# A change to a kernel

A Trainium2 kernel in Tile. Each change is traced through the code before it is run; then its result is given, and at the end why.

## The reference

~~~python
import numpy as np
def setup_inputs():
    num_nodes, in_features, out_features = 4096, 64, 64
    num_edges = 50000
    n_heads = 4
    return {
        "x": np.random.randn(num_nodes, in_features).astype(np.float32),
        "edge_index": np.random.randint(0, num_nodes, (2, num_edges)).astype(np.int32),
        "weight": np.random.randn(n_heads, in_features, out_features).astype(np.float32) * 0.02,
        "att_src": np.random.randn(n_heads, out_features).astype(np.float32) * 0.02,
        "att_dst": np.random.randn(n_heads, out_features).astype(np.float32) * 0.02,
    }
def reference(x: np.ndarray, edge_index: np.ndarray, weight: np.ndarray,
              att_src: np.ndarray, att_dst: np.ndarray) -> np.ndarray:
    num_nodes, in_features = x.shape
    n_heads, _, out_features = weight.shape
    x_proj = np.zeros((n_heads, num_nodes, out_features), dtype=np.float32)
    for h in range(n_heads):
        x_proj[h] = x @ weight[h]
    src_nodes = edge_index[0]
    dst_nodes = edge_index[1]
    num_edges = len(src_nodes)
    edge_scores = np.zeros((n_heads, num_edges), dtype=np.float32)
    for h in range(n_heads):
        src_att = np.sum(x_proj[h, src_nodes] * att_src[h], axis=-1)
        dst_att = np.sum(x_proj[h, dst_nodes] * att_dst[h], axis=-1)
        edge_scores[h] = src_att + dst_att
    edge_scores = np.where(edge_scores > 0, edge_scores, 0.2 * edge_scores)
    output = np.zeros((n_heads, num_nodes, out_features), dtype=np.float32)
    for h in range(n_heads):
        for i in range(num_edges):
            dst = dst_nodes[i]
            src = src_nodes[i]
            output[h, dst] += np.exp(edge_scores[h, i]) * x_proj[h, src]
    for h in range(n_heads):
        for dst in range(num_nodes):
            edges_to_dst = np.where(dst_nodes == dst)[0]
            if len(edges_to_dst) > 0:
                total = np.sum(np.exp(edge_scores[h, edges_to_dst]))
                output[h, dst] /= (total + 1e-8)
    return output.transpose(1, 0, 2).reshape(num_nodes, -1).astype(np.float32)
import numpy as _np_drawn
_drawn = setup_inputs
def setup_inputs():
    _np_drawn.random.seed(189195722)
    return _drawn()
~~~

## The kernel

This version passes the check below. Parts that the changes do not touch are left out, as marked.

~~~python
import dataclasses
from contextlib import ExitStack
import numpy as np
import concourse.bass as bass
import concourse.tile as tile
from concourse import mybir
from concourse._compat import with_exitstack
from concourse.masks import make_identity
P = 128
ALPHA = 0.2
F32 = mybir.dt.float32
BF16 = mybir.dt.bfloat16
I32 = mybir.dt.int32
OP = mybir.AluOpType
ACTF = mybir.ActivationFunctionType
AX = mybir.AxisListType.X
PSUM = bass.MemoryType.PSUM
L = 512
RUN = 8
NR = P // RUN
RL = RUN * L
RUN1 = 4
SETS = RUN // RUN1 * 2
W1 = L // SETS
W2 = 128
BD = 128
FINE = 2
SOON = 13
WARM = 26
EARLY = 12
REST = 2
LATER = 34
KPAD = float(1 << 24)
LOW = 80
HIGH = 24
BLOCK = 1 << 15
HALF = 1 << 14
FIELD = ~0x7F80
def av(a, off, *dims):
    return dataclasses.replace(a, offset=a.offset + off, ap=[list(a.ap[0])] + [list(d) for d in dims])
@with_exitstack
def kernel_body(ctx: ExitStack, tc: tile.TileContext, x: bass.AP, edge_index: bass.AP,
                         weight: bass.AP, att_src: bass.AP, att_dst: bass.AP, out: bass.AP):
    nc = tc.nc
    V, S, G, T = nc.vector, nc.scalar, nc.gpsimd, nc.tensor
    N, Din = x.shape
    H, _, Dout = weight.shape
    E = edge_index.shape[1]
    NB = N // P
    ND = -(-N // BD)
    NI = -(-ND // 8)
    SG = N // NR
    C = H * Dout
    CW = C + H
    XC = Din + H
    assert (N, Din, H, Dout) == (4096, 64, 4, 64)
    E0, rem = divmod(E, P)
    EL = E0 + (rem > 0)
# ... lines 59 to 61 left out
    skey1 = nc.dram_tensor("gat_sorted1", (1, P * L + W1), F32).ap()
    skey2 = nc.dram_tensor("gat_sorted2", (1, P * L + W2), I32).ap()
    bin_dram = nc.dram_tensor("gat_bins", (8 * NI, NR, 2, W2), BF16).ap()
    cst = ctx.enter_context(tc.tile_pool(name="cst", bufs=1))
    order = ExitStack()
    order.enter_context(tc.manual_schedule())
    eS = cst.tile([P, EL, 2], I32)
    eD = cst.tile([P, EL, 2], I32)
    EH = EL // 2
# ... lines 71 to 79 left out
    pidx = cst.tile([P, 1], I32)
    G.iota(pidx[:], pattern=[[1, 1]], base=0, channel_multiplier=1)
    io = cst.tile([P, P], I32)
    G.iota(io[:], pattern=[[1, P]], base=0, channel_multiplier=0)
    ident = cst.tile([P, P], F32)
    make_identity(nc, ident[:])
    def bits(name, shift, mask):
        i = cst.tile([P, 1], I32, name=f"{name}_i")
        f = cst.tile([P, 1], F32, name=f"{name}_f")
        V.tensor_scalar(out=i[:], in0=pidx[:], scalar1=shift, scalar2=mask, op0=OP.logical_shift_right,
                        op1=OP.bitwise_and)
        G.tensor_copy(out=f[:], in_=i[:])
        return f
# ... lines 93 to 95 left out
        G.tensor_scalar(out=f[:], in0=f[:], scalar1=-2.0, scalar2=1.0, op0=OP.mult, op1=OP.add)
        sj.append(f)
    sig4 = cst.tile([P, 1], F32)
    G.tensor_tensor(out=sig4[:], in0=sj[0][:], in1=sj[1][:], op=OP.mult)
    sig8 = cst.tile([P, 1], F32)
    G.tensor_tensor(out=sig8[:], in0=sig4[:], in1=sj[2][:], op=OP.mult)
    ioF = cst.tile([P, P], F32)
    V.tensor_copy(out=ioF[:], in_=io[:])
    nb1 = cst.tile([P, NR + 1], F32)
    V.tensor_scalar(out=nb1[:], in0=ioF[:, 0:NR + 1], scalar1=-float(SG), scalar2=0.5, op0=OP.mult, op1=OP.add)
# ... lines 106 to 112 left out
    mid = cst.tile([P, 2], F32)
    V.memset(mid[:, 0:1], 0.5 - N // 2)
    V.memset(mid[:, 1:2], upper)
    eps = cst.tile([P, 1], F32)
    G.memset(eps[:], 1e-8)
    ones = cst.tile([P, 1], F32)
    G.memset(ones[:], 1.0)
    goff = cst.tile([P, 1], F32)
    G.tensor_scalar(out=goff[:], in0=p8[:], scalar1=-float(SG * N), scalar2=None, op0=OP.mult)
    nb2 = cst.tile([P, ND + 1], F32)
    G.tensor_scalar(out=nb2[:], in0=ioF[:, 0:ND + 1], scalar1=-float(BD * SG), scalar2=-float(N * SG), op0=OP.mult,
                    op1=OP.max)
    G.tensor_scalar(out=nb2[:], in0=nb2[:], scalar1=0.5, scalar2=None, op0=OP.add)
    pF = cst.tile([P, 2], F32)
    G.tensor_copy(out=pF[:, 0:1], in_=pidx[:])
    G.tensor_scalar(out=pF[:, 1:2], in0=pF[:, 0:1], scalar1=float(P), scalar2=None, op0=OP.add)
    off1 = cst.tile([P, SETS], F32)
    for i in range(SETS):
        G.tensor_scalar(out=off1[:, i:i + 1], in0=pm8[:], scalar1=float(RUN1 * L), scalar2=float(8 * i * RUN1 * L),
                        op0=OP.mult, op1=OP.add)
    off2 = cst.tile([P, 1], F32)
    G.tensor_scalar(out=off2[:], in0=pm16[:], scalar1=float(RL), scalar2=None, op0=OP.mult)
    boff = cst.tile([P, NI], F32)
    pg = cst.tile([P, 1], F32)
    G.tensor_scalar(out=pg[:], in0=pm16[:], scalar1=-float(N * SG), scalar2=None, op0=OP.mult)
    for i in range(NI):
        G.tensor_scalar(out=boff[:, i:i + 1], in0=p16[:], scalar1=-float(BLOCK), scalar2=-float(8 * i * BLOCK),
                        op0=OP.mult, op1=OP.add)
        G.tensor_tensor(out=boff[:, i:i + 1], in0=boff[:, i:i + 1], in1=pg[:], op=OP.add)
    m16 = cst.tile([P, 16], F32)
    G.tensor_scalar(out=m16[:], in0=ioF[:, 0:16], scalar1=p8[:, 0:1], scalar2=None, op0=OP.is_equal)
    m8 = cst.tile([P, 8], F32)
    G.tensor_scalar(out=m8[:], in0=ioF[:, 0:8], scalar1=p16[:, 0:1], scalar2=None, op0=OP.is_equal)
    sel1 = cst.tile([P, SETS, P], F32)
    for i in range(SETS):
        G.tensor_scalar(out=sel1[:, i, :], in0=av(ioF[:], 8 * i, [0, 16], [1, 8]), scalar1=p4[:, 0:1], scalar2=None,
                        op0=OP.is_equal)
    sel2 = cst.tile([P, P], F32)
    G.tensor_scalar(out=sel2[:], in0=av(ioF[:], 0, [0, 8], [1, 16]), scalar1=p8[:, 0:1], scalar2=None,
                    op0=OP.is_equal)
    pad = cst.tile([1, W1], F32)
    G.memset(pad[:], KPAD)
    nc.gpsimd.dma_start(out=skey1[0:1, P * L:P * L + W1], in_=pad[:])
    padi = cst.tile([1, W2], I32)
    G.tensor_copy(out=padi[:], in_=pad[:, 0:W2])
    nc.gpsimd.dma_start(out=skey2[0:1, P * L:P * L + W2], in_=padi[:])
    identb = cst.tile([P, P], BF16)
    xa = cst.tile([P, NB, XC], BF16)
    AB = P + H
    adb = cst.tile([P, ND, AB], BF16)
    Wbd = cst.tile([P, 2, P], F32)
    wi1 = cst.tile([P, SETS], I32)
    ws1 = cst.tile([P, SETS], F32)
    we1 = cst.tile([P, SETS], F32)
    ws2 = cst.tile([P, NI], F32)
    we2 = cst.tile([P, NI], F32)
    over = cst.tile([1, 1], I32)
    long = cst.tile([P, 1], F32)
    most = cst.tile([1, 2], I32)
    class Sorter:
        def __init__(self, pool):
            self.a = [None, *(pool.tile([P, L], F32, name=n) for n in ("sA", "sB", "sZ", "sY"))]
        def begin(self, first):
            self.a[0] = first
            self.cur = 0
        def step(self, ring=4):
            s = self.a[self.cur]
            self.cur = self.cur % ring + 1
            return s, self.a[self.cur]
        def half(self, j, to=None):
            s, d = self.step()
            d = to or d
            h = 1 << j
            for o, op in ((0, OP.min), (h, OP.max)):
                V.tensor_tensor(out=av(d[:], o, [2 * h, L // (2 * h)], [1, h]),
                                in0=av(s[:], 0, [2 * h, L // (2 * h)], [1, h]),
                                in1=av(s[:], h, [2 * h, L // (2 * h)], [1, h]), op=op)
        def apart(self, j, width=L, cut=L // 2, right=False, at=0, mirror=False, opposed=False, ring=4, to=None):
# ... lines 191 to 202 left out
            for (o, *dims), op in ((parts[0], OP.min), (whole, OP.max), (parts[1], OP.min)):
# ... lines 204 to 213 left out
                if opposed:
                    V.scalar_tensor_tensor(out=out, in0=in1, scalar=-1.0, in1=in0, op0=OP.mult, op1=op)
                else:
                    V.tensor_tensor(out=out, in0=in0, in1=in1, op=op)
        def pairs(self, alone):
            k = 8
            was = self.cur
            for at in (0, L // 2):
                self.cur = was
                self.apart(k - 1, L // 2, at=at, mirror=True)
                for j in range(k - 2, k - 1 - alone, -1):
                    self.apart(j, L // 2, L // 4, True, at)
            for j in range(k - 1 - alone, -1, -1):
                self.apart(j)
        def rows(self, first, n=L):
            w8 = -(-n // 8) * 8
            w128 = n // 128 * 128 if n % 128 <= 8 else L
            for k in range(first, 10):
                w = w8 if k <= 3 else w128 if k <= 7 else L
                if k <= 7:
                    for j in range(k - 1, -1, -1):
                        self.apart(j, w, 256 if k == 7 else 192, mirror=j == k - 1, ring=3)
                        if k == 4 and j == 2 and w < w8:
                            V.tensor_copy(out=self.a[1][:, w:w8], in_=self.a[3][:, w:w8])
                else:
                    self.apart(k - 1, w, mirror=True)
                    for j in range(k - 2, -1, -1):
                        self.apart(j, w if j > 6 else w128 if j > 2 else w8, right=k == 9)
                if k == 7:
                    assert self.cur == 1
        def turn(self, parts):
            s, d = self.step()
            w = L // parts
            for i in reversed(range(parts)):
                V.transpose(out=d[:, i * w:(i + 1) * w], in_=s[:, i * w:(i + 1) * w])
        def runs(self, size, then, to=None, fine=0, between=()):
            sig, levels = (sig4, 2) if size == 4 else (sig8, 3)
            s, z = self.step()
            y = self.step()[1]
# ... lines 253 to 273 left out
            for j in range(8, fine - 1, -1):
                if todo:
                    self.half(j, to=to if j == fine else None)
                    todo.pop(0)(self.a[self.cur])
                else:
                    self.apart(j, right=True, to=to if j == fine else None)
            assert not todo
            return to or self.a[self.cur]
    def store(skey, t):
        nc.sync.dma_start(out=skey[0, 0:P * L].rearrange("(p e) -> p e", p=P), in_=t[:])
    def below(pool, v, n, nbnd, nt, room):
        sgn = pool.tile([P, room + 1], F32, name="sgn")
        G.memset(sgn[:, 0:1], float(n))
        junk = pool.tile([P, n], F32, name="junk")
        todo = [lambda b=b: S.activation(out=junk[:], in_=v, func=ACTF.Sign, bias=nbnd[:, b:b + 1], scale=1.0,
                                         accum_out=sgn[:, b:b + 1]) for b in range(1, nt + 1)]
        if room > nt:
            todo.append(lambda: S.copy(out=sgn[:, nt + 1:room + 1], in_=av(sgn[:], nt, [0, room - nt])))
        return sgn, todo
    def counts(pp, sgn, nt, sels):
        ps = pp.tile([P, len(sels), nt + 1], F32, name="cnt_ps")
        for i, sel in enumerate(sels):
            T.matmul(out=ps[:, i, :], lhsT=sel, rhs=sgn[:], start=(i == 0), stop=True, skip_group_check=True)
        return ps
    def bounds(pool, ps):
        cnt = pool.tile([P, SETS, NR + 1], F32, name="cnt")
        pick = [pool.tile([P, SETS, NR], F32, name=f"pick{o}") for o in range(2)]
        sum = [pool.tile([P, SETS], F32, name=f"sum{o}") for o in range(2)]
        sides = (ws1, we1)
        steps = [lambda: V.tensor_scalar(out=cnt[:], in0=ps[:], scalar1=-0.5, scalar2=RUN1 * EL / 2, op0=OP.mult,
                                         op1=OP.add)]
        for f in (lambda o: V.tensor_tensor(out=pick[o][:], in0=cnt[:, :, o:o + NR],
                                            in1=av(m16[:], 0, [0, SETS], [1, NR]), op=OP.mult),
                  lambda o: V.tensor_reduce(out=sum[o][:], in_=pick[o][:], axis=AX, op=OP.add),
                  lambda o: V.tensor_tensor(out=sides[o][:], in0=sum[o][:], in1=off1[:], op=OP.add)):
            steps += [lambda f=f, o=o: f(o) for o in range(2)]
        steps.insert(-1, lambda: V.tensor_copy(out=wi1[:], in_=ws1[:]))
        for f in steps:
            f()
    class Stretches:
        def __init__(self, pool):
            self.cnt = pool.tile([P, 8 * NI + 1], F32, name="cnt")
            self.pick = [pool.tile([P, NI, 8], F32, name=f"pick{o}") for o in range(2)]
            self.sum = [pool.tile([P, NI], F32, name=f"sum{o}") for o in range(2)]
            self.at = [pool.tile([P, NI], I32, name=f"at{o}") for o in range(2)]
            self.to = [pool.tile([P, NI], I32, name=f"to{o}") for o in range(2)]
        def count(self):
            V.tensor_scalar(out=self.cnt[:], in0=self.ps[:, 0, :], scalar1=-0.5, scalar2=RUN * L / 2, op0=OP.mult,
                            op1=OP.add)
        def steps(self, o):
            up = o * ((1 << FINE) - 1)
            return (lambda: V.tensor_tensor(out=self.pick[o][:], in0=av(self.cnt[:], o, [8, NI], [1, 8]),
                                            in1=av(m8[:], 0, [0, NI], [1, 8]), op=OP.mult),
                    lambda: V.tensor_reduce(out=self.sum[o][:], in_=self.pick[o][:], axis=AX, op=OP.add),
                    lambda: V.tensor_scalar(out=self.at[o][:], in0=self.sum[o][:], scalar1=off2[:, 0:1],
                                            scalar2=float(up), op0=OP.add, op1=OP.add),
                    lambda: V.tensor_scalar(out=self.to[o][:], in0=self.at[o][:], scalar1=FINE, scalar2=FINE,
                                            op0=OP.logical_shift_right, op1=OP.logical_shift_left))
        def rest(self):
            return list(self.steps(1)) + [lambda t=t, i=i: V.tensor_copy(out=t[:], in_=i[:])
                                          for t, i in ((ws2, self.to[0]), (we2, self.to[1]))]
    def longest(pool, pp, k):
        ws, we = ((ws1, we1), (ws2, we2))[k]
        ps = pp.tile([1, P], F32, name=f"mx_ps{k}")
        mx = pool.tile([P, ws.shape[1]], F32, name=f"mx{k}")
        V.tensor_tensor(out=mx[:], in0=we[:], in1=ws[:], op=OP.subtract)
        mx1 = pool.tile([P, 1], F32, name=f"mxr{k}")
        V.tensor_reduce(out=mx1[:], in_=mx[:], axis=AX, op=OP.max)
        T.transpose(out=ps[:], in_=mx1[:], identity=ident[:])
        V.tensor_reduce(out=most[:, k:k + 1], in_=ps[:], axis=AX, op=OP.max)
    def excess(pool, win):
        side = 1 << FINE
        d = pool.tile([P, SETS + NI + 2 * NI * side], F32, name="over_d")
        mx = pool.tile([P, 1], F32, name="over_m")
        assert W1 == W2 and LOW % side == HIGH % side == 0
        turn = lambda k, at, op: V.tensor_scalar(
            out=av(d[:], SETS + NI + k * NI * side, [side, NI], [1, side]), in0=av(win.r[:], at, [W2, NI], [1, side]),
            scalar1=float(HALF), scalar2=2.0 * W1, op0=op, op1=OP.mult)
        return [lambda: V.tensor_tensor(out=d[:, 0:SETS], in0=we1[:], in1=ws1[:], op=OP.subtract),
                lambda: V.tensor_tensor(out=d[:, SETS:SETS + NI], in0=we2[:], in1=ws2[:], op=OP.subtract),
                *(lambda: None for _ in range(4)),
                lambda: turn(0, HIGH - side, OP.is_ge), lambda: turn(1, LOW, OP.is_lt),
                lambda: V.tensor_reduce(out=mx[:], in_=d[:], axis=AX, op=OP.max),
                lambda: V.tensor_scalar(out=long[:], in0=mx[:], scalar1=float(W1), scalar2=None, op0=OP.is_gt)]
    def room(k, n):
        return nc.values_load(most[0:1, k:k + 1], min_val=0, max_val=RUN * n,
                              skip_runtime_bounds_check_because="a count of a run's edges")
    def fetch(pool, skey, start, n, to, what):
        w = start.shape[1]
        if start.dtype == I32:
            wi = start
        else:
            wi = pool.tile([P, w], I32, name=f"wi{what}")[:]
            V.tensor_copy(out=wi, in_=start)
        for i in range(w):
            G.indirect_dma_start(out=to[:, i * n:(i + 1) * n], out_offset=None, in_=skey[:, :],
                                 in_offset=bass.IndirectOffsetOnAxis(ap=wi[:, i:i + 1], axis=1))
    def group(pool, pp, start, between=(), busy=None, scores=None):
        fetch(pool, skey1, start, W1, raw, 1)
        kr = pool.tile([P, L], F32, name="kr")
# ... lines 374 to 382 left out
        def then():
            if between:
                for to, n in ((xa[:, :, 0:H], 0), (adb[:, :, P:AB], NB)):
                    S.copy(out=to, in_=scores[:, n:n + NB, :])
            for f in todo[SOON:]:
                f()
            if between:
                busy(EARLY, (sel2[:], sgn[:, WARM:WARM + 1]))
            st.ps = counts(pp, sgn, 8 * NI, [sel2[:]])
            if between:
                S.copy(out=adb[:, :, 0:P], in_=av(identb[:], 0, [0, ND], [1, P]))
                busy(LATER)
        ki = pool.tile([P, L], I32, name="ki")
        quiet = lambda keys: None
        store(skey2, so.runs(RUN, then, ki, FINE, [lambda keys: st.count(), *(between or (quiet, quiet)),
                                        *(lambda keys, f=f: f() for f in st.steps(0))]))
        return st
    def tables(pr, pps, scores):
        S.copy(out=identb[:], in_=ident[:])
        xf = pr.tile([P, NB, Din], F32)
        nc.scalar.dma_start(out=xf[:], in_=x.rearrange("(b p) d -> p b d", p=P))
        wS = pr.tile([Din, H, Dout], F32)
        nc.scalar.dma_start(out=wS[:], in_=weight.rearrange("h c o -> c h o"))
        attbd = pr.tile([P, 2, 4], F32)
        G.memset(attbd[:], 0.0)
        for h in range(H):
            for k, a in enumerate((att_src, att_dst)):
                nc.gpsimd.dma_start(out=attbd[(h % 2) * 64:(h % 2) * 64 + 64, h // 2, 2 * k + h % 2:2 * k + h % 2 + 1],
                                    in_=a[h:h + 1, :].rearrange("a o -> o a"))
# ... lines 412 to 415 left out
        uv = pr.tile([Din, 2, H], F32)
        for i in range(2):
            ps = pps.tile([P, Din], F32, tag="pp")
            T.transpose(out=ps[:], in_=wS[:, 2 * i:2 * i + 2, :], identity=ident[0:Din, 0:Din])
            wT = pr.tile([P, Din], F32, name=f"wT{i}")
            S.copy(out=wT[:], in_=ps[:])
            ps2 = pps.tile([Din, 4], F32, tag="pp")
            T.matmul(out=ps2[:], lhsT=wT[:], rhs=attbd[:, i, :], start=True, stop=True)
            S.copy(out=uv[:, :, 2 * i:2 * i + 2], in_=av(ps2[:], 0, [2, 2], [1, 2]))
        S.copy(out=xa[:, :, H:XC], in_=xf[:])
        xT = pr.tile([Din, N], F32)
        place = lambda n: 2 * n % N + 2 * n // N
        for q in range(NB // 4):
            ps = pps.tile([Din, 4, P], F32, tag="pp")
            for i in range(4):
                T.transpose(out=ps[:, i, :], in_=xf[:, 4 * q + i, :], identity=ident[:])
            S.copy(out=av(xT[:], place(4 * q * P), [2, 4 * P]), in_=av(ps[:], 0, [1, 4 * P]))
            if q == 3:
                yield
        assert NB == ND
        for k, nodes in enumerate((lambda b: av(xT[:], place(b * P), [2, P]), lambda b: xT[:, b * BD:(b + 1) * BD])):
            for b in range(NB):
                T.matmul(out=scores[:, k * NB + b, :], lhsT=nodes(b), rhs=uv[:, k, :], start=(k == 0 and b == 0), stop=True,
                         skip_group_check=True)
    NT = NR
    VW = Dout + 2
    AW = H * VW
    class Windows:
        def __init__(self, pool, start):
            self.win = pool.tile([P, NI, W2], I32, name="win")
            self.r = pool.tile([P, NI, W2], I32, name="r")
            self.t = pool.tile([P, NI, 2, W2], I32, name="t")
            self.tb = pool.tile([P, NI, 2, W2], BF16, name="tb")
            fetch(pool, skey2, start, W2, self.win[:].rearrange("p i e -> p (i e)"), 2)
        def unpack(self, i):
            t, tb = self.t[:, i], self.tb[:, i]
            r = self.r[:, i, :]
            V.tensor_scalar(out=r, in0=self.win[:, i, :], scalar1=boff[:, i:i + 1], scalar2=None, op0=OP.add)
            V.tensor_scalar(out=t[:, 1, :], in0=r, scalar1=7, scalar2=None, op0=OP.logical_shift_right)
            V.tensor_scalar(out=t[:, 0, :], in0=r, scalar1=FIELD, scalar2=None, op0=OP.bitwise_and)
            (G if i else V).tensor_copy(out=tb, in_=t)
            nc.sync.dma_start(out=bin_dram[8 * i:8 * i + 8].rearrange("b g k e -> (b g) k e"), in_=tb)
    CH = ((0, 6), (6, 6), (12, 4))
    AHEAD = 5
    S0 = P + H
    XW = 208
    PW = 256
    class Blocks:
        def __init__(self, ctx, sink):
            pool = lambda **kw: ctx.enter_context(tc.tile_pool(**kw))
            self.bcp = pool(name="bc", bufs=4)
            self.bp = pool(name="blk", bufs=2)
            self.wp = pool(name="wvs", bufs=1)
            self.psx = pool(name="ps_x", bufs=2, space=PSUM)
            self.psa = pool(name="ps_a", bufs=1, space=PSUM)
            self.sink = sink
            self.bc, self.oh, self.ex, self.xs, self.wv, self.val = ({} for _ in range(6))
            self.full = set()
            self.narrow = sink.apart and [self.wp.tile([P, 3 * NT * W2], BF16, name=f"oh{i}") for i in range(2)]
        def clear(self):
            for oh in self.narrow:
                G.memset(av(oh[:], W2 + LOW, [2 * W2, NT], [1, W2 - LOW]), 0.0)
                G.memset(av(oh[:], 2 * NT * W2, [W2, NT], [1, HIGH]), 0.0)
        def load(self, b, parts=((0, NT),)):
            if b < ND:
                t = self.bcp.tile([P, 2 * NT * W2], BF16, name="bc")
                for t0, n in parts:
                    nc.sync.dma_start(out=t[:, t0 * PW:(t0 + n) * PW],
                                      in_=dataclasses.replace(bin_dram[b], offset=bin_dram[b].offset + t0 * PW,
                                                              ap=[[0, P], [1, n * PW]]))
                self.bc[b] = t
        def spread(self, b, c, tb, row, copy):
            if c == 0:
                self.bc[b] = self.bcp.tile([P, 2 * NT * W2], BF16, name="bc")
            t0, n = CH[c]
            ps = self.psx.tile([P, CH[0][1], PW], F32, name="ps")
            for i in range(n):
                T.matmul(out=ps[:, i, :], lhsT=av(identb[:], row(t0 + i), [0, P]), rhs=tb, start=(i % 2 == 0),
                         stop=True, skip_group_check=True)
            copy(out=self.bc[b][:, t0 * PW:(t0 + n) * PW], in_=av(ps[:], 0, [1, n * PW]))
        def onehot(self, b, t0=0, nt=NT, between=lambda: None):
            if b >= ND:
                between()
                return
            narrow = self.narrow and b > 0
            if t0 == 0:
                self.oh[b] = self.narrow[b % 2] if narrow else (self.wp if self.narrow else self.bp).tile(
                    [P, 3 * NT * W2], BF16, name="oh")
            oh, bc = self.oh[b], self.bc[b]
            lo, hi = (LOW, HIGH) if narrow else (W2, 0)
            e = (2 * t0 * W2, [2 * W2, nt], [1, W2 + lo])
            V.tensor_scalar(out=av(oh[:], *e), in0=av(bc[:], *e), scalar1=pF[:, 0:1], scalar2=None, op0=OP.is_equal)
            between()
            V.tensor_scalar(out=av(oh[:], (2 * NT + t0) * W2 + hi, [W2, nt], [1, W2 - hi]),
                            in0=av(bc[:], (2 * t0 + 1) * W2 + hi, [2 * W2, nt], [1, W2 - hi]),
                            scalar1=pF[:, 1:2], scalar2=None, op0=OP.is_equal)
        def gather(self, b, c, told=False):
            if b >= ND:
                return
            oh = self.oh[b]
            if c == 0:
                self.ex[b] = self.bp.tile([P, 2, NT, H, 2], BF16, name="ex")
                self.xs[b] = self.bp.tile([P, NT, XW], BF16, name="xs")
            ex, xs = self.ex[b], self.xs[b]
            t0, n = CH[c]
            ps = self.psx.tile([P, CH[0][1], PW], F32, name="ps")
            hot = lambda k: oh[:, k * W2:(k + 1) * W2]
            kinds = [lambda i, t, **how: T.matmul(out=ps[:, i, P:P + XC], lhsT=hot(2 * t + 1), rhs=xa[:, 2 * t, :], **how),
                     lambda i, t, **how: T.matmul(out=ps[:, i, 0:S0], lhsT=hot(2 * t), rhs=adb[:, b, :], **how),
                     lambda i, t, **how: T.matmul(out=ps[:, i, P:P + XC], lhsT=hot(2 * NT + t), rhs=xa[:, 2 * t + 1, :],
                                                  **how)]
            if c == 0 and b > 2:
                kinds = [kinds[0], kinds[2], kinds[1]]
            for i in range(n):
                for k in range(2):
                    kinds[k](i, t0 + i, start=(i % 2 == 0 and k == 0), stop=False, skip_group_check=True)
            for i in range(n):
                kinds[2](i, t0 + i, start=False, stop=True, skip_group_check=True)
            if told:
                assert n % 2 == 0 and n < CH[0][1]
                T.matmul(out=ps[0:1, n, 0:1], lhsT=long[:], rhs=ones[:], start=True, stop=True)
                V.tensor_scalar(out=over[:], in0=ps[0:1, n, 0:1], scalar1=0.5, scalar2=None, op0=OP.is_gt)
            for k, scale in enumerate((1.0, ALPHA)):
                S.activation(out=ex[:, k, t0:t0 + n],
                             in_=av(ps[:], P, [PW, n], [1, H], [0, 2]), func=ACTF.Exp, scale=scale)
            S.copy(out=xs[:, t0:t0 + n, 0:P + XC], in_=ps[:, 0:n, 0:P + XC])
            if c == len(CH) - 1:
                self.oh.pop(b), self.bc.pop(b)
        def weights(self, b, t0=0, n=NT, eng=G):
            if b >= ND:
                return
            ex = self.ex[b]
            if t0 == 0:
                self.val[b] = self.bp.tile([P, NT, AW], BF16, name="val")
                self.wv[b] = self.bp.tile([P, NT, H, 2], BF16, name="wv")
            wv = self.wv[b][:, t0:t0 + n]
            V.tensor_tensor(out=wv, in0=ex[:, 0, t0:t0 + n], in1=ex[:, 1, t0:t0 + n], op=OP.max)
            if eng is G:
                self.pairs(b, t0, n, G)
            if t0 + n == NT:
                self.ex.pop(b)
        def values(self, b, t0=0, n=NT):
            xs, val, wv = self.xs[b][:], self.val[b][:], self.wv[b][:]
            self.full.add(b)
            V.tensor_tensor(out=av(val, t0 * AW, [VW, H * n], [1, Din]),
                            in0=av(xs, S0 + t0 * XW, [XW, n], [0, H], [1, Din]),
                            in1=av(wv, 2 * t0 * H, [2, H * n], [0, Din // 2], [1, 2]), op=OP.mult)
        def pairs(self, b, t0, n, eng):
            eng.tensor_copy(out=av(self.val[b][:], t0 * AW + Dout, [VW, H * n], [1, 2]),
                            in_=av(self.wv[b][:], 2 * t0 * H, [2, H * n], [1, 2]))
        def product(self, b, c):
            eng = G if b else V
            self.weights(b, *CH[c], eng)
            self.values(b, *CH[c])
            if eng is V:
                self.pairs(b, *CH[c], V)
        def lastly(self, b, c):
            t0, n = CH[c]
            xs, ex = self.xs[b], self.ex[b]
            if c == 0:
                self.wv[b] = []
                self.val[b] = self.bp.tile([P, NT, AW], BF16, name="val")[:].rearrange("p t c -> p (t c)")
            wv = self.wp.tile([P, n, H, 2], BF16, name=f"wv{c}")
            V.tensor_tensor(out=wv[:], in0=ex[:, 0, t0:t0 + n], in1=ex[:, 1, t0:t0 + n], op=OP.max)
            self.wv[b].append((wv, t0, n))
            V.tensor_tensor(out=av(self.val[b], t0 * C, [Dout, H * n], [1, Din]),
                            in0=av(xs[:], S0 + t0 * XW, [XW, n], [0, H], [1, Din]),
                            in1=av(wv[:], 0, [2, H * n], [0, Din // 2], [1, 2]), op=OP.mult)
            if c == len(CH) - 1:
                self.ex.pop(b)
        def last(self, b):
            xs, val = self.xs[b], self.val[b]
            self.sink.project(b - 2)
            acc = self.psa.tile([P, L], F32, name="acc")[:, 0:H]
            ps = [self.psx.tile([P, CH[0][1], PW], F32, name="ps") for i in range(2)]
            to = [t[:, 0, 0:BD] for t in ps]
            for c, (wv, t0, n) in enumerate(self.wv[b]):
                end = c == len(CH) - 1
                for k in (0, 1, 2) if c == 0 else (2, 0, 1):
                    for t in range(t0, t0 + n):
                        how = dict(start=(t == 0), stop=(t == NT - 1), skip_group_check=True)
                        if k == 2:
                            T.matmul(out=acc, lhsT=xs[:, t, 0:P], rhs=av(wv[:], 2 * H * (t - t0), [2, H]), **how)
                        else:
                            T.matmul(out=to[k], lhsT=val[:, t * C + k * P:t * C + (k + 1) * P], rhs=xs[:, t, 0:BD], **how)
                    if end:
                        self.sink.take_turned(b, acc if k == 2 else to[k], k * BD)
                    if end and k == 0:
                        self.sink.project(b - 1)
                    if c == 0 and k == 1:
                        self.sink.turn(b - 1)
                if c == 0:
                    self.lastly(b, len(CH) - 1)
                    self.sink.give(b - 2)
                    self.sink.invert(b - 1)
            self.sink.give(b - 1)
            self.sink.finish(b, [t[:, 2, 0:P] for t in ps], self.psa.tile([P, L], F32, name="wait", tag="acc")[:])
        def sums(self, b, t0=0, n=NT, between={}):
            xs, val = self.xs[b], self.val[b]
            if t0 == 0:
                self.acc = self.psa.tile([P, L], F32, name="acc")
            acc = self.acc[:]
            how = dict(skip_group_check=True)
            for t in range(t0, t0 + n):
                T.matmul(out=acc[:, 0:AW], lhsT=xs[:, t, 0:P], rhs=val[:, t, :], start=(t == 0), stop=(t == NT - 1),
                         **how)
                if t in between:
                    between[t]()
            if t0 + n == NT:
                self.sink.take(b, acc[:, 0:AW])
                self.val.pop(b), self.xs.pop(b), self.wv.pop(b)
        def start(self):
            for c in range(len(CH)):
                self.gather(0, c)
            self.onehot(1)
            self.weights(0)
        def run(self, first=0, also={}, checks=()):
            checks = list(checks)
            told = first + len(checks) + 1 if checks else -1
            assert told < ND - 1
            for b in range(first, ND):
                apart = self.sink.apart and b == ND - 2
                if self.sink.apart and b == ND - 1:
                    self.last(b)
                    continue
                self.load(b + 4, CH if self.sink.apart and b == ND // 2 else ((0, NT),))
                if b not in self.full:
                    for t0, n in ((0, CH[2][0]), CH[2]):
                        self.values(b, t0, n)
                for c in range(2):
                    self.gather(b + 1, c)
                self.sink.project(b - 2)
                self.onehot(b + 2, between=lambda: self.sink.give(b - 2))
                if checks:
                    checks.pop(0)()
                self.sink.invert(b - 1)
                self.sums(b, 0, AHEAD)
                self.gather(b + 1, 2, told=b == told)
                if apart:
                    self.lastly(b + 1, 0)
                else:
                    self.weights(b + 1)
                self.sums(b, AHEAD, NT - AHEAD, between={11: lambda: self.sink.turn(b - 1, 0), 13: lambda: self.sink.turn(b - 1, 1)})
                if apart:
                    self.lastly(b + 1, 1)
                if b in also:
                    also[b]()
    class Finish:
        def __init__(self, ctx):
            self.apart = True
            self.den, self.sum, self.aT, self.inv = {}, {}, {}, {}
            self.fp = ctx.enter_context(tc.tile_pool(name="fin", bufs=2))
            self.psf = ctx.enter_context(tc.tile_pool(name="ps_f", bufs=1, space=PSUM))
            self.pt = None
        def take(self, b, acc):
            self.sum[b] = self.fp.tile([P, C], F32, name="sum")
            S.copy(out=self.sum[b][:], in_=av(acc, 0, [VW, H], [1, Dout]))
            self.den[b] = self.fp.tile([P, H], F32, name="den")
            S.activation(out=self.den[b][:], in_=av(acc, Dout, [VW, H]), func=ACTF.Identity, bias=eps[:, 0:1])
        def turn(self, b, *halves):
            if b not in self.sum:
                return
            if self.pt is None:
                self.pt = self.psf.tile([P, 2 * C], F32, name="pt", tag="pf")
            for k in halves or (0, 1):
                T.transpose(out=self.pt[:, C + k * P:C + (k + 1) * P],
                            in_=self.sum[b][:, k * P:(k + 1) * P], identity=ident[:])
            if 1 in (halves or (1,)):
                self.sum.pop(b)
                self.aT[b] = self.fp.tile([P, C], F32, name="aT")
                S.copy(out=self.aT[b][:], in_=self.pt[:, C:2 * C])
        def project(self, b):
            for k in range(2):
                if b in self.aT:
                    T.matmul(out=self.pt[:, k * P:(k + 1) * P], lhsT=self.aT[b][:, k * P:(k + 1) * P],
                             rhs=Wbd[:, k, :], start=True, stop=True, skip_group_check=True)
        def invert(self, b):
            if b not in self.den:
                return
            self.inv[b] = self.fp.tile([P, H], F32, name="inv")
            V.reciprocal(out=self.inv[b][:], in_=self.den.pop(b)[:])
        def scaled(self, b, res, pf, h, n):
            V.tensor_tensor(out=res[:, h:h + n], in0=av(pf, 0, [Dout, n], [1, Dout]),
                            in1=av(self.inv[b][:], h, [1, n], [0, Dout]), op=OP.mult)
        def store(self, b, res):
            nc.sync.dma_start(out=out.rearrange("(c b a) e -> b a c e", c=2, b=ND)[b],
                              in_=res[:].rearrange("p h o -> p (h o)"))
        def give(self, b):
            if b not in self.aT:
                return
            self.aT.pop(b)
            res = self.fp.tile([P, H, Dout], F32, name="res", bufs=3)
            self.scaled(b, res, self.pt[:, 0:C], 0, H)
            self.store(b, res)
        def take_turned(self, b, acc, at):
            n = acc.shape[-1]
            if n == H:
                self.den[b] = self.fp.tile([P, H], F32, name="den")
                S.activation(out=self.den[b][:], in_=acc, func=ACTF.Identity, bias=eps[:, 0:1])
                return
            part = self.fp.tile([P, n], F32, name=f"part{at}")
            S.copy(out=part[:], in_=acc)
            self.aT.setdefault(b, []).append(part[:])
        def finish(self, b, to, wait):
            self.invert(b)
            res = self.fp.tile([P, H, Dout], F32, name="res", bufs=3)
            for k, t in enumerate(self.aT.pop(b)):
                T.matmul(out=to[k], lhsT=t, rhs=Wbd[:, k, :], start=True, stop=True, skip_group_check=True)
                self.scaled(b, res, to[k], k * H // 2, H // 2)
            self.store(b, res)
            hold, held = res[:].rearrange("p h o -> p (h o)")[:, P:C], self.fp.tile([P, 1], F32, name="held")
# ... lines 727 to 731 left out
            V.tensor_copy(out=self.fp.tile([1, 1], F32, name="held")[:], in_=wait[0:1, 1:2])
    class Total:
        def __init__(self, total):
            self.apart = False
            self.total = total
        def take(self, b, acc):
            V.tensor_tensor(out=self.total[:, b, :], in0=acc, in1=self.total[:, b, :], op=OP.add)
        def turn(self, b, *halves):
            pass
        def project(self, b):
            pass
        def invert(self, b):
            pass
        def give(self, b):
            pass
    def advance(pool, ws, we, w, what):
        n = ws.shape[1]
        at = pool.tile([P, n], F32, name=f"at{what}")
        gone = pool.tile([P, n], F32, name=f"gone{what}")
        V.tensor_tensor(out=gone[:], in0=ws[:], in1=we[:], op=OP.is_ge)
        V.tensor_scalar(out=at[:], in0=ws[:], scalar1=-1.0, scalar2=float(P * L), op0=OP.mult, op1=OP.add)
        V.tensor_tensor(out=at[:], in0=at[:], in1=gone[:], op=OP.mult)
        V.tensor_tensor(out=at[:], in0=at[:], in1=ws[:], op=OP.add)
        V.tensor_scalar(out=ws[:], in0=ws[:], scalar1=float(w), scalar2=None, op0=OP.add)
        return at
    key = cst.tile([P, L], F32)
    raw = cst.tile([P, L], F32)
    so = Sorter(cst)
    first = ExitStack()
    so1 = first.enter_context(tc.tile_pool(name="sort1", bufs=1))
    pr = first.enter_context(tc.tile_pool(name="pre", bufs=1))
    blocks = Blocks(first, Finish(first))
    class Lent:
        def __init__(self, pool, tag):
            self.pool, self.tag = pool, tag
        def tile(self, shape, dt, name="lent", tag=None):
            return self.pool.tile(shape, dt, name=name, tag=self.tag)
    few = Lent(blocks.sink.psf, "pf")
    scores = blocks.psa.tile([P, NB + ND, H], F32, name="scores", tag="acc")
    sli = so1.tile([P, EL], I32)
    dli = so1.tile([P, EL], I32)
    uF = so1.tile([P, EL], F32)
    dF = so1.tile([P, EL], F32)
    kF = so1.tile([P, EL], F32)
# ... lines 776 to 778 left out
    sgn, todo = below(so1, av(eS[:], 0, [2, EL]), EL, nb1, NR, NR)
    for i, (e, n) in enumerate(((0, EH), (EH, EL - EH))):
        c = slice(e, e + n)
        S.activation(out=dF[:, c], in_=av(eD[:], 2 * e, [2, n]), func=ACTF.Sign, bias=mid[:, 0:1], scale=1.0)
        S.activation(out=dF[:, c], in_=dF[:, c], func=ACTF.Identity, bias=mid[:, 1:2], scale=upper)
# ... lines 784 to 786 left out
    def keyed(e, n):
        src = av(eS[:], 2 * e, [2, n])
        dst = av(eD[:], 2 * e, [2, n])
        c = slice(e, e + n)
        add = dict(op0=OP.mult, op1=OP.add)
        return [lambda: V.tensor_scalar(out=sli[:, c], in0=src, scalar1=2 * N - SG, scalar2=None, op0=OP.bitwise_and),
                lambda: V.tensor_scalar(out=dli[:, c], in0=dst, scalar1=BD // 2 - 1, scalar2=None, op0=OP.bitwise_and),
                lambda: V.scalar_tensor_tensor(out=uF[:, c], in0=sli[:, c], scalar=float(N // BD - 1), in1=src, **add),
                lambda: V.scalar_tensor_tensor(out=kF[:, c], in0=dli[:, c], scalar=1.0 / SG - 1.0, in1=dst, **add),
                lambda: V.scalar_tensor_tensor(out=uF[:, c], in0=kF[:, c], scalar=2.0 * SG / BD, in1=uF[:, c], **add),
                lambda: V.scalar_tensor_tensor(out=key[:, c], in0=uF[:, c], scalar=float(BD), in1=dF[:, c], **add)]
    left, right = keyed(0, EH), keyed(EH, EL - EH)
    for f in (*left[:4], right[0], left[4], right[1], left[5], *right[2:]):
        f()
    cps = counts(few, sgn, NR, [sel1[:, i, :] for i in range(SETS)])
    rest = tables(pr, Lent(blocks.psx, "ps"), scores)
    next(rest)
    blocks.clear()
    so.rows(1, EL)
    store(skey1, so.runs(RUN1, lambda: next(rest, None)))
    bounds(so1, cps)
    with first as st:
        so2 = st.enter_context(tc.tile_pool(name="sort2", bufs=1))
        def busy(n, behind=None):
            t = blocks.psa.tile([P, L], F32, name="warm", tag="acc")
            if behind:
                T.matmul(out=t[:, 0:1], lhsT=behind[0], rhs=behind[1], start=True, stop=True)
            for i in range(n):
                T.matmul(out=t[:], lhsT=identb[:], rhs=av(identb[:], 0, [0, 4], [1, P]), start=True, stop=True)
        kb0 = so2.tile([P, W2], I32)
        t0 = so2.tile([P, 2, W2], I32)
        tb0 = so2.tile([P, 2, W2], BF16)
        def relative(keys):
            V.tensor_scalar(out=kb0[:], in0=keys[:, 0:W2], scalar1=goff[:, 0:1], scalar2=None, op0=OP.add)
        def split(keys):
            V.tensor_scalar(out=t0[:, 0, :], in0=kb0[:], scalar1=FIELD, scalar2=None, op0=OP.bitwise_and)
            V.tensor_scalar(out=t0[:, 1, :], in0=kb0[:], scalar1=7, scalar2=None, op0=OP.logical_shift_right)
            S.copy(out=tb0[:], in_=t0[:])
            for c in range(len(CH)):
                blocks.spread(0, c, tb0[:], lambda t: RUN * t, S.copy)
                if c:
                    busy(4 - c)
        stretches = group(so2, few, wi1[:], (relative, split), busy, scores)
        win = Windows(cst, stretches.to[0][:])
        for c in range(len(CH)):
            blocks.onehot(0, *CH[c])
            blocks.gather(0, c)
            if c == 1:
                busy(2)
        busy(7)
        checks = stretches.rest() + excess(so2, win)
        for f in checks[:4]:
            f()
        blocks.product(0, 0)
        win.unpack(0)
        for b in range(2, 5):
            blocks.load(b, CH if b == 2 else ((0, NT),))
        for c in (1, 2):
            blocks.product(0, c)
        for c in range(len(CH)):
            blocks.spread(1, c, win.tb[:, 0], lambda t: NT + t, S.copy)
            blocks.onehot(1, *CH[c])
            if c == 1:
                busy(3)
        for c in range(len(CH)):
            blocks.sums(0, *((0, 10), (10, 3), (13, 3))[c])
            blocks.gather(1, c)
        for c in range(len(CH)):
            blocks.onehot(2, *CH[c])
            blocks.product(1, c)
        again = []
        tc.mark_branch_hint_location("done", "LikelyTaken", engines=mybir.ALL_ENGINES)
        blocks.run(1, {**{b: lambda i=i: win.unpack(i) for b, i in ((1, 1), (4, 2), (8, 3))},
                       ND - 2: lambda: again.append(nc.values_load(over[0:1, 0:1], min_val=0, max_val=1,
                                                                   skip_runtime_bounds_check_because="0 or 1"))},
                   checks[4:])
    order.close()
    with tc.If(again[0] > 0, label="done"):
        with tc.tile_pool(name="all", bufs=1) as al:
            with tc.tile_pool(name="pp2", bufs=1, space=PSUM) as pp2:
                longest(al, pp2, 0)
            n1 = room(0, EL)
            total = al.tile([P, ND, AW], F32)
            V.memset(total[:], 0.0)
            with tc.For_i(0, n1, W1):
                at1 = advance(al, ws1, we1, W1, 1)
                with tc.tile_pool(name="sort3", bufs=1) as so3, tc.tile_pool(name="pp3", bufs=1, space=PSUM) as pp3:
                    for f in group(so3, pp3, at1[:]).rest():
                        f()
                    longest(so3, pp3, 1)
                m2 = room(1, L)
                with tc.For_i(0, m2, W2):
                    with ExitStack() as st:
                        win = Windows(st.enter_context(tc.tile_pool(name="win", bufs=1)), advance(al, ws2, we2, W2, 2)[:])
                        for i in range(NI):
                            win.unpack(i)
                        blocks = Blocks(st, Total(total))
                        for b in range(4):
                            blocks.load(b)
                        blocks.onehot(0)
                        blocks.start()
                        blocks.run()
            with ExitStack() as st:
                fin = Finish(st)
                for b in range(ND):
                    fin.take(b, total[:, b, :])
                    fin.turn(b)
                    fin.project(b)
                    fin.invert(b)
                    fin.give(b)
_INS = ['x', 'edge_index', 'weight', 'att_src', 'att_dst']
_OUTS = [((4096, 256), 'float32')]
def kernel(**inputs):
# ... lines 900 to 906 left out
    for name in _INS:
# ... lines 908 to 911 left out
        args.append(nc.dram_tensor(f"in_{name}_dram", a.shape, _mybir.dt.from_np(a.dtype), kind="ExternalInput").ap())
    for i, (shape, dtype) in enumerate(_OUTS):
        dt = _mybir.dt.from_np(_np.dtype(dtype))
        args.append(nc.dram_tensor(f"out_{i}_dram", shape, dt, kind="ExternalOutput").ap())
    with _tile.TileContext(nc) as tc:
        kernel_body(tc, *args)
    r = _run(nc, [arrays], core_ids=[0])
    got = tuple(r.results[0][f"out_{i}_dram"] for i in range(len(_OUTS)))
    return got[0]
~~~

## The check

Each version is built for the chip and then run in the instruction-level simulator with its race detector on. The run must end, and the outputs must be finite and agree with the reference within bounds. A version can fail by a data race, a semaphore race, a deadlock, NaN or inf, wrong values, a read of memory that it has not written, or a refusal by the build. The simulator fills memory that was never written with NaN and refuses most reads of bytes that still belong to an earlier tile. Tile gives a tile its slot at its first write; tiles of one tag take their slots in the order in which the code first writes them, while other ready work may be reordered; a deadlock over slots is found when the kernel is built.

## Change 1, to the kernel above

~~~diff
--- before.py
+++ after.py
@@ -351,7 +351,7 @@
             scalar1=float(HALF), scalar2=2.0 * W1, op0=op, op1=OP.mult)
         return [lambda: V.tensor_tensor(out=d[:, 0:SETS], in0=we1[:], in1=ws1[:], op=OP.subtract),
                 lambda: V.tensor_tensor(out=d[:, SETS:SETS + NI], in0=we2[:], in1=ws2[:], op=OP.subtract),
-                *(lambda: None for _ in range(4)),
+                *(lambda: None for _ in range(8)),
                 lambda: turn(0, HIGH - side, OP.is_ge), lambda: turn(1, LOW, OP.is_lt),
                 lambda: V.tensor_reduce(out=mx[:], in_=d[:], axis=AX, op=OP.max),
                 lambda: V.tensor_scalar(out=long[:], in0=mx[:], scalar1=float(W1), scalar2=None, op0=OP.is_gt)]
@@ -450,11 +450,12 @@
         def unpack(self, i):
             t, tb = self.t[:, i], self.tb[:, i]
             r = self.r[:, i, :]
-            V.tensor_scalar(out=r, in0=self.win[:, i, :], scalar1=boff[:, i:i + 1], scalar2=None, op0=OP.add)
-            V.tensor_scalar(out=t[:, 1, :], in0=r, scalar1=7, scalar2=None, op0=OP.logical_shift_right)
-            V.tensor_scalar(out=t[:, 0, :], in0=r, scalar1=FIELD, scalar2=None, op0=OP.bitwise_and)
-            (G if i else V).tensor_copy(out=tb, in_=t)
-            nc.sync.dma_start(out=bin_dram[8 * i:8 * i + 8].rearrange("b g k e -> (b g) k e"), in_=tb)
+            def end():
+                V.tensor_scalar(out=t[:, 0, :], in0=r, scalar1=FIELD, scalar2=None, op0=OP.bitwise_and)
+                (G if i else V).tensor_copy(out=tb, in_=t)
+                nc.sync.dma_start(out=bin_dram[8 * i:8 * i + 8].rearrange("b g k e -> (b g) k e"), in_=tb)
+            return [lambda: V.tensor_scalar(out=r, in0=self.win[:, i, :], scalar1=boff[:, i:i + 1], scalar2=None, op0=OP.add),
+                    lambda: V.tensor_scalar(out=t[:, 1, :], in0=r, scalar1=7, scalar2=None, op0=OP.logical_shift_right), end]
     CH = ((0, 6), (6, 6), (12, 4))
     AHEAD = 5
     S0 = P + H
@@ -476,23 +477,24 @@
             for oh in self.narrow:
                 G.memset(av(oh[:], W2 + LOW, [2 * W2, NT], [1, W2 - LOW]), 0.0)
                 G.memset(av(oh[:], 2 * NT * W2, [W2, NT], [1, HIGH]), 0.0)
+        def room(self, b):
+            if b not in self.bc:
+                self.bc[b] = self.bcp.tile([P, 2 * NT * W2], BF16, name="bc")
+            return self.bc[b]
         def load(self, b, parts=((0, NT),)):
             if b < ND:
-                t = self.bcp.tile([P, 2 * NT * W2], BF16, name="bc")
+                t = self.room(b)
                 for t0, n in parts:
                     nc.sync.dma_start(out=t[:, t0 * PW:(t0 + n) * PW],
                                       in_=dataclasses.replace(bin_dram[b], offset=bin_dram[b].offset + t0 * PW,
                                                               ap=[[0, P], [1, n * PW]]))
-                self.bc[b] = t
         def spread(self, b, c, tb, row, copy):
-            if c == 0:
-                self.bc[b] = self.bcp.tile([P, 2 * NT * W2], BF16, name="bc")
             t0, n = CH[c]
             ps = self.psx.tile([P, CH[0][1], PW], F32, name="ps")
             for i in range(n):
                 T.matmul(out=ps[:, i, :], lhsT=av(identb[:], row(t0 + i), [0, P]), rhs=tb, start=(i % 2 == 0),
                          stop=True, skip_group_check=True)
-            copy(out=self.bc[b][:, t0 * PW:(t0 + n) * PW], in_=av(ps[:], 0, [1, n * PW]))
+            copy(out=self.room(b)[:, t0 * PW:(t0 + n) * PW], in_=av(ps[:], 0, [1, n * PW]))
         def onehot(self, b, t0=0, nt=NT, between=lambda: None):
             if b >= ND:
                 between()
@@ -838,25 +840,28 @@
         for f in checks[:4]:
             f()
         blocks.product(0, 0)
-        win.unpack(0)
-        for b in range(2, 5):
-            blocks.load(b, CH if b == 2 else ((0, NT),))
+        for f in win.unpack(0):
+            f()
+        for b in range(1, 5):
+            blocks.load(b, (CH[2:], CH)[b - 1] if b < 3 else ((0, NT),))
         for c in (1, 2):
             blocks.product(0, c)
+        for c in range(2):
+            blocks.spread(1, c, win.tb[:, 0], lambda t: NT + t, S.copy)
+        blocks.onehot(1, *CH[0])
+        blocks.sums(0, 0, CH[2][0])
+        blocks.gather(1, 0)
+        blocks.onehot(1, *CH[1])
+        blocks.sums(0, *CH[2])
+        blocks.gather(1, 1)
+        blocks.onehot(1, *CH[2])
+        blocks.gather(1, 2)
         for c in range(len(CH)):
-            blocks.spread(1, c, win.tb[:, 0], lambda t: NT + t, S.copy)
-            blocks.onehot(1, *CH[c])
-            if c == 1:
-                busy(3)
-        for c in range(len(CH)):
-            blocks.sums(0, *((0, 10), (10, 3), (13, 3))[c])
-            blocks.gather(1, c)
-        for c in range(len(CH)):
+            blocks.product(1, c)
             blocks.onehot(2, *CH[c])
-            blocks.product(1, c)
         again = []
         tc.mark_branch_hint_location("done", "LikelyTaken", engines=mybir.ALL_ENGINES)
-        blocks.run(1, {**{b: lambda i=i: win.unpack(i) for b, i in ((1, 1), (4, 2), (8, 3))},
+        blocks.run(1, {**{b + k: f for b, i in ((1, 1), (6, 2), (12, 3)) for k, f in enumerate(win.unpack(i))},
                        ND - 2: lambda: again.append(nc.values_load(over[0:1, 0:1], min_val=0, max_val=1,
                                                                    skip_runtime_bounds_check_because="0 or 1"))},
                    checks[4:])
@@ -879,7 +884,8 @@
                     with ExitStack() as st:
                         win = Windows(st.enter_context(tc.tile_pool(name="win", bufs=1)), advance(al, ws2, we2, W2, 2)[:])
                         for i in range(NI):
-                            win.unpack(i)
+                            for f in win.unpack(i):
+                                f()
                         blocks = Blocks(st, Total(total))
                         for b in range(4):
                             blocks.load(b)
~~~

### Trace

1. The hunks in order.
- `excess`: four empty steps become eight. This moves the `turn` reads of `win.r`, `mx`, `long` and the index `told` to later trips.
- `Windows.unpack`: returns three steps instead of issuing them. Step 0 writes `r`, step 1 writes `t[:, 1, :]`, and `end` writes `t[:, 0, :]`, `tb` and `bin_dram[8i:8i+8]`.
- `Blocks.room`, `load`, `spread`: the `bc` tile (pool `bc`, `bufs=4`) is made on first demand and kept in `self.bc[b]`.
- Prologue: block 1 chunk `CH[2]` comes by DMA and chunks 0 and 1 by `spread`. `busy(3)` (tag `acc`) goes. `sums`, `gather`, `onehot` and `product` are reordered.
- `blocks.run` argument: the unpack steps go into `also` at b = 1..3, 6..8, 12..14.
- Fallback loop: calls the three steps in place.

2. Constants. NR = NT = 16, ND = 32, NI = 4, SETS = 4, W1 = W2 = 128, PW = 256. `win.r` is [128, 4, 128]. `bin_dram` has 32 blocks, and unpack i fills blocks 8i..8i+7.

3. Do the loads of `bin_dram` follow the writes? In `run`, `self.load(b + 4, ...)` stands at the head of trip b and `also[b]()` at its end.
- i = 1: keys 1, 2, 3. `end` comes at the close of trip 3 and block 8 is loaded at the head of trip 4. The write is first.
- i = 2: keys 6, 7, 8. `end` comes at the close of trip 8 and block 16 is loaded in trip 12. The write is first.
- i = 3: keys 12, 13, 14. `end` comes at the close of trip 14 and block 24 is loaded in trip 20. The write is first.

No key meets `ND - 2` = 30. Blocks 1..7 come from `win.unpack(0)`, called whole before the load loop. The steps of one window run add, shift, end in rising b, so `r` is written before both reads inside the window.

4. Do the `turn` reads of `win.r` follow the last write of `r`? The read is `in0=av(win.r[:], at, [W2, NI], [1, side])`, which covers all four windows, i = 3 included. The write of `r[:, 3, :]` is step 0 of `win.unpack(3)`, now `also[12]`, at the end of trip 12.

The count of `checks`: `rest()` gives 4 steps plus 2 copies, 6 in all. `excess` gives 2 + 8 + 2 + 1 + 1 = 14, so the total is 20. `checks[:4]` run in the prologue and `checks[4:]` has 16 entries. One is popped per trip, entry j at trip b = 1 + j.
- j = 0, 1: copies to `ws2`, `we2` (b = 1, 2).
- j = 2, 3: subtractions (b = 3, 4).
- j = 4..11: empty (b = 5..12).
- j = 12: `turn(0, ...)` at b = 13.
- j = 13: `turn(1, ...)` at b = 14.
- j = 14: reduce at b = 15.
- j = 15: `long` at b = 16.

The same count on the passing code puts `turn(0)` at b = 9, one trip after `unpack(3)` at the end of trip 8. Both versions show that margin of one trip, which confirms the count. Here the first read at trip 13 follows the write at the end of trip 12. Every part of `d` is written by trip 14, before the reduce at 15.

5. `told = first + len(checks) + 1` = 1 + 16 + 1 = 18. `assert told < ND - 1` holds, since 18 < 31. `long` is written at trip 16 and read by the matmul in `gather(19, 2, told=True)` at trip 18, with n = 4 satisfying its assert. `over` is loaded at the end of trip 30, twelve trips after it is written.

6. The slots of `bc`. The load loop is `for b in range(1, 5)`, with b = 1 taking `CH[2:]` = ((12, 4),), b = 2 taking `CH`, and b = 3, 4 whole. `self.bc[0]` was popped in `gather(0, 2)` before this loop. Its last readers are the `onehot(0, ...)` instructions, which depend on nothing later. First writes go bc0, bc1, bc2, bc3, bc4. Three of the new tiles take free slots and the fourth takes bc0's, so four are live in four slots.

In the passing code bc1 came fifth; the count is the same. bc5 at trip 1 needs the slot of bc1, whose readers `onehot(1, ...)` all precede it in the code. No cycle forms.

Can `room` return a stale tile? Each b is popped at `gather(b, 2)` and never requested again. The fallback builds a new `Blocks` with an empty `bc`.

7. Is all of bc1 written before it is read? The DMA writes columns 12·256..16·256 = 3072..4096. `spread` with c = 0 writes 0..1536 and with c = 1 writes 1536..3072. The three ranges are disjoint and cover 4096 = 2·16·128.

Is the DMA's content what `spread` gave? `bin_dram[0:8]` is written as `"b g k e -> (b g) k e"`, so partition 16b + g holds block b, group g. `spread` picked row `NT + t`, which is block 1, group t. The load reads `bin_dram[1]` at offset `t0 * PW` with partition step 0, which gives groups 12..15 of block 1 on every partition. Both give the same bf16 values.

`onehot(1, 0, 6)` reads groups 0..5, `onehot(1, 6, 6)` groups 6..11 and `onehot(1, 12, 4)` groups 12..15, each after its writer in the code.

8. The new order of `sums(0)` and `gather(1)`. `product(0, c)` for c = 0, 1, 2 precedes `sums`, so `val[0]` is whole. `sums(0, 0, 12)` covers t = 0..11, with `start=(t == 0)` and a new `acc` tile. `sums(0, 12, 4)` covers 12..15, stops at 15 and calls `take`. Between the two calls stands `gather(1, 0)`, whose `start` matmuls write `psx` tiles.

The Trainium skill, page "PSUM — Partial Sum Buffer", states that a first matmul clears the written-bits only in the bank holding its output. `acc` lies in pool `ps_a`, another bank, so the open sum survives. No `busy` tile of tag `acc` is made between the two calls. Removing `busy(3)` removes matmuls into a tile nobody reads and one use of the single slot.

`gather(1, c)` follows `onehot(1, *CH[c])` for each c, and reads only `hot(2t)`, `hot(2t+1)` and `hot(2NT+t)` for t in that chunk.

9. The `ps` tag has two slots: spread 0, spread 1, then gathers 0, 1, 2. Each is released by ScalarE instructions that come earlier in the code than the tile two places on. `xs`, `ex`, `val` and `wv` hold blocks 0 and 1 in `bufs=2`, and block 2's tiles come in trip 1, after `take(0)`. Neither tag can wait on a later instruction.

10. `product(1, c)` before `onehot(2, ...)`. The first reads `ex[1]`, written by the three gathers. The second writes `narrow[0]` from bc2 and shares no buffer with it. `narrow[1]` is written chunk by chunk on VectorE, while TensorE reads other columns. No new operand form appears. No tile is added, so space does not grow.

11. The fallback loop calls add, shift and end in the old instruction order, with `i` bound per call of `unpack`. Lines left out of `group`, `runs`, `tables` and `finish` touch none of the moved steps as far as the printed lines show.

12. Weighing. No step found a fault. The riskiest new access is the read of `win.r[:, 3, :]` by `turn(0, ...)`. It is closed by `range(8)`, which sets that read at trip 13, after `also[12]`. Next is the load of block 8 at trip 4, closed by `end` at `also[3]`. The version should build, run to the end and agree with the reference.

Verdict before the run: it passes the check (chance of passing: 88 in 100).

### Result

The version passed the check. It also gave the right result on a Trainium2 chip.

## Why change 1 passed

A near version read memory that it had not written, or went out of bounds:

~~~text
RuntimeError: Attempt to read data for sbuf tensor r_963 (id: 104) accessed memory that's partially uninitialized
~~~

From that version to this one:

~~~diff
--- before.py
+++ after.py
@@ -352,5 +352,5 @@
         return [lambda: V.tensor_tensor(out=d[:, 0:SETS], in0=we1[:], in1=ws1[:], op=OP.subtract),
                 lambda: V.tensor_tensor(out=d[:, SETS:SETS + NI], in0=we2[:], in1=ws2[:], op=OP.subtract),
-                *(lambda: None for _ in range(4)),
+                *(lambda: None for _ in range(8)),
                 lambda: turn(0, HIGH - side, OP.is_ge), lambda: turn(1, LOW, OP.is_lt),
                 lambda: V.tensor_reduce(out=mx[:], in_=d[:], axis=AX, op=OP.max),
~~~

The tightest place is the read of `win.r` in `excess`: `in0=av(win.r[:], at, [W2, NI], [1, side])` spans all four windows. After the change, `r` of window 3 is first written by step 0 of `win.unpack(3)`, keyed 12 by `(12, 3)`, and `also[b]()` stands at the end of the trip.

The deciding rule comes from the code and the check: a read must follow its first write in the order the code issues them, since the simulator refuses most reads that do not, the VectorE read of `win.r` here among them. `checks[4:]` is popped once per trip from b = 1: two copies, two subtractions, the empty steps, then `turn(0, HIGH - side, OP.is_ge)`. With `range(8)` that read falls at trip 1 + 4 + 8 = 13, after the write.

With `range(4)` it falls at trip 9, when windows 0, 1 and 2 are written (prologue, trips 1 and 6) and window 3 is not. That fits the message on `r_963`, "partially uninitialized". The message names no reader; `turn(0, ...)` is likely, being the first such read.

The original kernel had `range(4)` too. There `(8, 3)` unpacked window 3 at the end of trip 8, one trip before the read. The near version on a chip: not run.

The trace in hindsight. Step 4 decided it: 6 + 14 = 20 checks, 16 left for `run`, `turn(0, ...)` at trip 13 against the write at the end of trip 12. The near version's message confirms that this was the riskiest access.

Step 6 says "In the passing code bc1 came fifth". There bc0 came first, `range(2, 5)` wrote bc2, bc3 and bc4, and bc1 was the fifth, so that quote holds on recount.

Step 11 rested on left-out lines of `group`, `runs`, `tables` and `finish`; the pass settles that doubt, and the slot counts of steps 6 and 9.

To carry over. When a writer is moved to a later trip of an unrolled loop, recount the trip of every reader whose position is set by a count of empty steps, and check that it still falls after the first write of the last slice it spans.
